# A change to a kernel

A Trainium2 kernel in raw Bass. Each change is traced through the code before it is run; then its result is given, and at the end why.

## The inputs

From the reference program:

~~~python
D_MODEL = 1024
BATCH = 1
SEQ = 512
DEPTH = 2
GRID_W = 64
CTX_LEN = 256
D_MIX = D_MODEL
HEAD_DIM = 64
POOL_GROUPS = 4
POOL_WINDOWS = (2, 4, 8, 16)
POOL_DIM = D_MIX // 4
POOL_GROUP_DIM = POOL_DIM // POOL_GROUPS
NA_HEADS = (D_MIX - POOL_DIM) // 2 // HEAD_DIM
NA_DIM = NA_HEADS * HEAD_DIM
NA_KH = 8
NA_KW = 16
RET_HEADS = (D_MIX - POOL_DIM - NA_DIM) // HEAD_DIM
RET_DIM = RET_HEADS * HEAD_DIM
RET_CHUNK = 128
D_FF = 2816
CONV_W = 3
ROPE_BASE = 10000.0
ROT_QUARTER = HEAD_DIM // 4
EPS = 1e-6
NEG_INF = -1e30
IN_SIZES = (POOL_DIM, NA_DIM, NA_DIM, NA_DIM, RET_DIM, RET_DIM, RET_DIM, RET_DIM)
IN_DIM = sum(IN_SIZES)
SPLIT_POINTS = tuple(int(s) for s in np.cumsum(IN_SIZES)[:-1])
DEPTH_2 = 1
MEM_TOKENS = 256
MLA_HEADS = 8
MLA_NOPE = 64
MLA_ROPE = 32
MLA_V = 64
MLA_Q_RANK = 256
MLA_KV_RANK = 128
Q_BLOCK = 128
HY_WIDTH = D_MODEL - MLA_HEADS * MLA_V
HY_ORDER = 2
HY_DIRS = 2
HY_BANDS = 16
HY_EMB = 1 + 2 * HY_BANDS
HY_FFN = 64
HY_TARGET = 1e-2
OFF_Q = 0
def setup_inputs(seed=0):
    out = dict(first_inputs(seed))
    for name, value in second_inputs(seed + 1).items():
        if name != "x":
            out[name + "_2"] = value
    return out
def setup_inputs(seed=0):
    import zlib
    import numpy as np
    out = dict(_drawn_inputs(seed))
    spreads = {}
    factors = {'norm1_g': 3.088,
     'na_rpb': 8.0,
     'ret_gn_g': 7.065,
     'norm2_g': 2.959,
     'conv_b': 2.903,
     'q_norm_g_2': 3.444,
     'hy_freq_2': 5.769,
     'attn_out_g_2': 3.779,
     'hy_out_g_2': 3.539,
     'cross_norm_g_2': 8.0,
     'mem_norm_g_2': 8.0,
     'ffn_norm_g_2': 2.827,
     'b_route_group_2': 23.953,
     'b_route_expert_2': 14.23,
     'final_norm_g_2': 7.795}
    for name, (base, spread) in spreads.items():
        noise = np.random.default_rng([zlib.crc32(name.encode()), seed]).standard_normal(out[name].shape)
        drawn = base * np.exp(spread * noise) if base else spread * noise
        out[name] = __import__('jax').numpy.asarray(drawn.astype(out[name].dtype))
    for name, factor in factors.items():
        out[name] = (out[name] * factor).astype(out[name].dtype)
    return out
~~~

## The kernel

This version passes the check below. Parts that the changes do not touch are left out, as marked.

~~~python
import contextlib
import dataclasses
import math
import numpy as np
import concourse.bass as bass
from concourse import mybir
from concourse.alu_op_type import AluOpType as ALU
F32 = mybir.dt.float32
F32R = mybir.dt.float32r
ACT = mybir.ActivationFunctionType
AX = mybir.AxisListType.X
P = 128
D = 1024
KT = D // P
S = 512
# ... lines 16 to 18 left out
GRID_W = 64
# ... lines 20 to 29 left out
MLA_HEADS = 8
MEM_HEADS = 4
EXPERTS = 32
# ... lines 33 to 36 left out
NFFT = 2 * S
# ... lines 38 to 44 left out
POOL, NAQ, NAK, RQ, RK, GATE, NAV, RV, NPX = 0, 2, 5, 8, 11, 14, 17, 20, 23
MIXED = (0, 1, 2, 3, 4, 8, 9, 10)
MQ, MKV, MKR, HY = 0, 2, 3, 4
def strip_plan():
    plan = []
# ... lines 50 to 53 left out
    for l in range(DEPTH):
        for c in range(0, NPX * P, 256):
            plan.append((("w_in", l), r(D), feature[c:c + 256]))
        plan += modulation[MOD_FIRST:MOD_SECOND] if l == 0 else modulation[MOD_SECOND:]
        for c in range(0, D, 256):
            plan.append((("w_out", l), r(D), r(c, c + 256)))
        for m in range(FT):
            plan.append((("w_up", l), r(D), np.concatenate([r(m * P, m * P + P), D_FF + r(m * P, m * P + P)])))
        for c in range(0, D, P):
# ... lines 63 to 72 stand in the diff
        for c in range(0, D, 512):
            plan.append((("w_out_2", 0), r(half * 512, half * 512 + 512), r(c, c + 512)))
    for name, cols in (("w_mkv_2", 2 * D), ("w_mq_2", D), ("w_mo_2", D)):
        for c in range(0, cols, 256):
            plan.append(((name, 0), r(D), r(c, c + 256)))
    return plan
# ... lines 79 to 85 left out
class Columns:
    def __init__(self):
        self.at, self.n = {}, 0
    def add(self, name, count):
        self.at[name] = self.n
# ... lines 91 to 131 left out
def constants():
# ... lines 133 to 143 left out
    ang = np.stack([(pos // GRID_W).astype(np.float32)[None, :] * freq[:, None],
                    (pos % GRID_W).astype(np.float32)[None, :] * freq[:, None]]).astype(np.float32)
    within = np.arange(P) % 64
    axis, i = within // 32, within % 16
    a = ang[axis, i]
    sign = np.where(np.arange(P) % 32 < 16, -1.0, 1.0)[:, None]
    out["rope"] = np.concatenate([np.cos(a), sign * np.sin(a)], axis=1)
    i = np.arange(P)[None, :]
    out["ramp"] = np.concatenate([np.maximum(i - p, 0), np.maximum(p - i, 0), i == p, np.broadcast_to(i + 1, (P, P)),
# ... lines 153 to 166 stand in the diff
        return 2 * np.pi * (np.asarray(n)[:, None] * np.asarray(k)[None, :] % (2 * NFFT)) / NFFT
    n, low = TOKENS_BY_PARITY, np.concatenate([2 * np.arange(P), 2 * np.arange(P) + 1])
    weight = np.where(low == 0, 1.0, 2.0) / NFFT
    cos, sin = np.cos(angle(n, low)) * weight, np.sin(angle(n, low)) * weight
    sin[256:, 0] = np.sin(angle(n[256:], [256]))[:, 0] * 2.0 / NFFT
    taps = [tiled(m) for m in (cos, sin)]
# ... lines 173 to 182 left out
    ang = (np.float32(2.0 * math.pi) * tt[:, None] * bands[None, :] / np.float32(S)).astype(np.float32)
# ... lines 184 to 219 left out
    for i, ((name, l), rows, cols) in enumerate(PLAN):
# ... lines 221 to 241 left out
class Signal:
    def __init__(self, nc, name):
        self.sem = nc.alloc_semaphore(name)
        self.base = self.n = 0
    def up(self, by=1):
        self.n += by
        return self.sem
    def at(self, k):
        return self.base + k
# ... lines 251 to 255 left out
def settle(engine, instruction, signal):
    instruction.then_inc(signal.up(), 1)
    engine.wait_ge(signal.sem, signal.now())
class Unit:
    def __init__(self, need, weight, tiles, partitions, width, rows=None, first=0, onto=False, carry=False):
        self.need, self.weight, self.tiles, self.rows, self.onto, self.carry = need, weight, tiles, rows, onto, carry
        self.partitions, self.width, self.first = partitions, width, first
        self.pieces = [(a, b) for a, b in ((first, min(first + width, 512)), (512, first + width)) if a < b]
class Deferred:
    def __init__(self, b, l, which, need_ctx, squares, rstd, rooms, stream_first=False):
        self.b, self.l, self.which = b, l, which
        self.first = 0 if need_ctx else CTX
        self.width = T if need_ctx else S
        self.squares, self.rstd = tiles_in(self.width, squares)[0:4], rstd[:, 0:self.width]
        self.rooms = rooms
        self.segments = [(0, S, CTX - self.first, 0)] + ([(S, T, 0, 1)] if need_ctx else [])
        if stream_first:
            self.segments = [(0, S, 0, 0), (S, T, S, 1)]
        self.area, self.offset = b.ps[:, 3072:4096], self.first
        shift = 0 if which == 0 else 3 * KT
        self.shift = lambda k: b.mods[:, l, :, shift + k]
# ... lines 277 to 289 left out
    def square(self, act, k):
# ... lines 291 to 293 left out
        dst = self.squares[0] if k == 0 else self.squares[1 + (k - 1) % 3]
        act.activation(dst, self.b.h[:, k, 0:self.width], ACT.Square).then_inc(squared.up(), 1)
# ... lines 296 to 321 left out
    def root(self, act, area):
        summed, rooted = self.b.sig("summed"), self.b.sig("rooted")
        act.wait_ge(summed.sem, summed.at(1))
        act.activation(self.rstd, area[:, 0:self.width], ACT.Sqrt, scale=1.0 / D, bias=EPS).then_inc(rooted.up(), 1)
# ... lines 326 to 343 left out
class FilterFeatures:
    def __init__(self, b):
        self.b = b
        self.h = tiles_in(S, b.big[:, 16384:17408])
        b.features = self.h[1]
        self.steps = b.h[0:64, 0:2, S:T]
        self.done, self.ready, self.sined = b.sig("features_done"), b.sig("reduced"), b.sig("sined")
# ... lines 351 to 368 left out
    def on_scalar(self, act, i):
# ... lines 370 to 372 left out
            decay = b.work[:, 8192:10240]
            act.activation(decay, decay, ACT.Abs)
        if i in (3, 6):
            n = i // 6
# ... lines 377 to 393 stand in the diff
        self.low_x = [b.rounded(b.p2[:, m, :]) for m in (MQ, MQ + 1, MKV)]
    def q(self, h):
        return self.b.big[:, 12288 + h * S:12288 + (h + 1) * S]
    def k(self, h):
        room = (0, 3, 6, 9, 1, 4, 7, 10)[h]
        return self.b.xn[:, room * S:(room + 1) * S]
    def v(self, t):
# ... lines 401 to 418 stand in the diff
            else:
                mm = pe.matmul(self.place(n), x[2][:, h * P:(h + 1) * P], w[1][:, 512:1024], start=i == 0, stop=i == 2)
        mm.then_inc(self.done.up(), 1)
# ... lines 422 to 432 stand in the diff
        if kind == "k" and h == 4:
# ... lines 434 to 451 stand in the diff
            dve.tensor_copy(self.k(turn - 1)[64:96, :], self.b.p2[64:96, MKR, :])
class PairNorm:
    offset = 0
    def __init__(self, b, rooms, totals, passing, rstd, first_rstd):
        self.b, self.rooms, self.totals, self.passing, self.rstd, self.first_rstd = b, rooms, totals, passing, rstd, first_rstd
        self.areas = [b.bank(6), b.bank(7)]
# ... lines 458 to 465 left out
    def on_scalar(self, act):
        b = self.b
        squared, added, varied, rooted = b.sig("squared"), b.sig("squares_added"), b.sig("varied"), b.sig("rooted")
        for n in range(2 * KT):
# ... lines 470 to 472 left out
            dst = self.totals[which] if k == 0 else self.passing[which]
            act.activation(dst, b.x[:, k, :], ACT.Square, scale=b.v("final_g", k) if which else 1.0).then_inc(squared.up(), 1)
# ... lines 475 to 499 left out
        settle(dve, dve.scalar_tensor_tensor(out=self.rstd, in0=self.areas[1], scalar=1.0 / D, in1=self.rstd, op0=ALU.mult, op1=ALU.add), varied)
# ... lines 501 to 506 left out
class OutputNorm:
    offset = 0
    def __init__(self, b, rooms, root):
        self.b, self.rooms, self.root = b, rooms, root
# ... lines 511 to 529 left out
class MemoryNorm:
    offset = 0
    def __init__(self, b, rooms, memory, squares, rstd, token_rstd):
        self.b, self.rooms, self.memory, self.squares, self.rstd, self.token_rstd = b, rooms, memory, squares, rstd, token_rstd
        self.areas = [b.bank(7, 256), b.bank(6)]
        self.token_area = b.bank(7)[:, 256:258]
# ... lines 536 to 577 left out
class ModulationProducts:
    def __init__(self, b, first, count, bank, partial, resident=None, turn=1):
        self.b, self.first, self.count, self.partial, self.resident = b, first, count, partial, resident
        assert count <= 16
        self.partial_ps, self.sums_ps = bank[:, 0:256], bank[:, 256:512]
        self.copied, self.summed, self.turn = b.sig("partial_copied"), b.sig("partial_summed"), turn
# ... lines 584 to 590 left out
        at = 2 * n
# ... lines 592 to 601 left out
    def copy(self, act):
        act.wait_ge(self.b.done.sem, self.end)
        act.activation(self.partial, self.partial_ps, ACT.Copy).then_inc(self.copied.up(), 1)
    def sum(self, pe):
        pe.wait_ge(self.copied.sem, self.copied.at(self.turn))
# ... lines 607 to 609 left out
    def finish(self, dve, gained=None):
        b, vstep = self.b, self.b.sig("vector_step")
        dve.wait_ge(self.summed.sem, self.summed.at(self.turn))
        ps = self.sums_ps[:, 0:64].rearrange("p (t n s) -> p n t s", t=2, s=2)
# ... lines 614 to 627 left out
class Builder:
    def __init__(self, nc, t, out):
# ... lines 630 to 649 left out
        self.work = alloc("work", 10872, twin=True)
        self.ps = nc.alloc_psum_tensor("ps", [P, 4096], F32)[:, :]
        self.ident = self.base[:, 0:P]
        self.ones = self.base[:, P:2 * P]
# ... lines 654 to 668 left out
        self.ramp, self.ramp_landed = self.work[:, 9728:10370], nc.alloc_semaphore("ramp_landed")
        self.hyena_landed = nc.alloc_semaphore("hyena_landed")
        self.landed = [nc.alloc_semaphore(f"strip_landed_{i}") for i in range(RING)]
        self.done = self.sig("product_done")
        self.joined = None
    def sig(self, name):
        if name not in self.signals:
            self.signals[name] = Signal(self.nc, name)
        return self.signals[name]
# ... lines 678 to 692 left out
    def v(self, name, i=0, n=1):
        a = VEC[name] + i
        return self.vec[:, a:a + n]
    def bank(self, b, width=512, rows=P, first=0):
        return self.ps[first:first + rows, b * 512:b * 512 + width]
# ... lines 698 to 700 left out
    def load_strips(self, sp, most=RING):
# ... lines 702 to 720 left out
    def split_ahead(self, count, first=None):
        views = []
        first = len(self.freed_at) if first is None else first
# ... lines 724 to 755 left out
        done, taken = self.done, self.sig("taken_by_vector")
    def project(self, units, strips, finish, sources, banks_each=1, prefetch=None, deferred=None, add=None, gpsimd=None,
                early=None, following_strip=False, loads=None, following_halves=False, after=None, beside=None, tiles_ahead=0, waiting=(0, 0),
                add_from=0, late=range(0), arrive=None, release=None):
        first = len(self.freed_at)
        done, taken = self.done, self.sig("taken_by_vector")
# ... lines 762 to 771 left out
        def place(i):
            a = (i % slots) * banks_each * 512 + units[i].first
            return self.ps[0:units[i].partitions, a:a + units[i].width]
# ... lines 775 to 798 left out
        with self.stage() as block:
            @block.tensor
            def _(pe):
                seen_strips, seen_tiles = 0, 0
                self.keep_multiplying(pe, self.bank(7), waiting[0])
                for i, u in enumerate(units):
# ... lines 805 to 812 left out
                    for j, tile in enumerate(u.tiles):
# ... lines 814 to 824 left out
                        for n, (w, x) in enumerate(passes):
                            weight = u.weight(w, j)
# ... lines 827 to 898 left out
    def attention(self, heads, nq, width, depth, q, k, v, outs, scale, tmp, modulation=None, prefetch=None, ahead=0, normed_pairs=None, paired=None,
# ... lines 900 to 902 left out
        exped, normed, turned = self.sig("exponentials"), self.sig("normalised"), self.sig("turned")
        copied, valued, stored = self.sig("turned_copied"), self.sig("valued"), self.sig("stored")
        vstep = self.sig("vector_step")
        n_out = len(outs(0))
        units = heads * nq
# ... lines 908 to 1093 left out
        done, evicted, shifted, vstep = self.done, self.sig("taken_by_vector"), self.sig("tile_shifted"), self.sig("vector_step")
# ... lines 1095 to 1099 left out
        finish, add = self.input_finish(0, deferred)
# ... lines 1101 to 1105 left out
        place = lambda i: self.ps[:, i * 1024:(i + 1) * 1024]
# ... lines 1107 to 1251 left out
        px, whole, rstd = self.px, self.whole(l), deferred.rstd
# ... lines 1253 to 1279 left out
        finish, add = self.input_finish(l, deferred)
        begun = 0 if l else 4
        units = [Unit([(m - begun) // 2], halves(m), range(KT), P, T + 2 if whole[m] else S + 2, first=0 if whole[m] else CTX) for m in range(begun, NPX)]
# ... lines 1283 to 1337 left out
        values_turned, values_copied, table_landed = self.sig("values_turned"), self.sig("values_copied"), self.sig("table_landed")
        turning = [self.bank(2 + n, 384) for n in range(4)]
        exchange = self.xn[:, 5888:6016]
# ... lines 1341 to 1343 left out
        first, end = (MOD_FIRST, MOD_CONTEXT) if l == 0 else (MOD_SECOND, MOD_STRIPS)
# ... lines 1345 to 1348 left out
        turned, copied, valued, stored = self.sig("turned"), self.sig("turned_copied"), self.sig("valued"), self.sig("stored")
        vstep, zeroed = self.sig("vector_step"), self.sig("zeroed")
        units, ahead = 12, 4
        bias_in = [self.sig(f"bias_landed_{i}") for i in range(ahead)]
        pbuf = [a.rearrange("p (e k) -> p e k", e=2) for a in tiles_in(1024, w[:, 0:3072], self.high[0][:, 0:1024])]
        cos, sin = self.rope_table[:, 0:S], self.rope_table[:, S:2 * S]
        rotated = self.sig("rotated")
# ... lines 1356 to 1412 left out
                def exchange_rows(i):
                    n = 15 + i
                    pe.wait_ge(values_copied.sem, values_copied.at(n - 3))
                    pe.matmul(self.bank(2 + n % 4), exchange, px[:, RQ + i, 0:S], start=True, stop=True).then_inc(values_turned.up(), 1)
# ... lines 1417 to 1495 left out
                def rotate(step):
                    i, part = divmod(step, 3)
                    tile, swapped = px[:, RQ + i, 0:S], px[:, NAV + i, 0:S]
                    if part == 0:
                        dve.tensor_tensor(swapped, swapped, sin, ALU.mult).then_inc(rotated.up(), 1)
                    elif part == 1:
                        dve.tensor_tensor(tile, tile, cos, ALU.mult).then_inc(rotated.up(), 1)
                    else:
                        dve.wait_ge(rotated.sem, rotated.at(2 * i + 2))
                        dve.tensor_tensor(tile, tile, swapped, ALU.add)
# ... lines 1506 to 1571 left out
        copied, pool_evicted, stored, stepped = self.sig("turned_copied"), self.sig("pool_evicted"), self.sig("stored"), self.sig("vector_step")
# ... lines 1573 to 1599 left out
        at = [0]
# ... lines 1601 to 1606 left out
        table = self.ramp
# ... lines 1608 to 1611 left out
        at[0] = 1560
# ... lines 1613 to 1617 left out
        sq, rstd = [px[:, NAK + i, :] for i in range(2)], [px[:, NAK + 2, :], px[:, NAV + 2, :]]
# ... lines 1619 to 1623 left out
        turned, decayed, updated = self.sig("turned"), self.sig("keys_decayed"), self.sig("state_updates")
        carried, queried = self.sig("states_carried"), self.sig("queries_decayed")
        weighed, valued, stored = self.sig("weighed"), self.sig("valued"), self.sig("stored")
        squared, varied, rooted, gated = self.sig("squared"), self.sig("varied"), self.sig("rooted"), self.sig("gated")
# ... lines 1628 to 1849 left out
        units = [Unit([m // 2], halves(m), range(KT), P, width) for m in range(KT)]
# ... lines 1851 to 1866 left out
        self.project(units, 4, finish, banks_each=2, prefetch=prefetch, add=add, gpsimd=gpsimd, after=after,
                     following_strip=bool(next_sources), following_halves=bool(next_sources), tiles_ahead=tiles_ahead, waiting=waiting,
                     sources=[(src(k)[:, 0:width], room) for k, room in zip(range(KT), rooms or tiles_in(width, self.work))])
# ... lines 1870 to 1878 left out
    def ffn_up(self, l, need_ctx, deferred):
# ... lines 1880 to 1891 left out
        done, evicted, shifted, convolved = self.sig("product_done"), self.sig("scaled"), self.sig("shifted"), self.sig("convolved")
        silued, zeroed, vstep, gated = self.sig("silued"), self.sig("zeroed"), self.sig("vector_step"), self.sig("gated")
# ... lines 1894 to 1898 left out
        first = len(self.freed_at)
# ... lines 1900 to 1936 left out
        with self.stage() as block:
# ... lines 1938 to 2022 left out
            def _(dve):
# ... lines 2024 to 2027 left out
                def evict(i, c):
                    ps = products[i % 2][c]
# ... lines 2030 to 2034 left out
                def convolve(i, c):
# ... lines 2036 to 2038 left out
                    if i >= 2:
                        dve.wait_ge(gated.sem, gated.at(len(runs) * (i - 1)))
# ... lines 2041 to 2043 left out
                def gate(i):
                    dve.wait_ge(silued.sem, silued.at(i + 1))
                    dve.wait_ge(convolved.sem, convolved.at(2 * i + 2))
                    for a, b, o, at, s in runs:
                        o -= 1
                        dve.tensor_tensor(g[:, i, a:b], cv[:, i % 2, 0, o:o + b - a], cv[:, i % 2, 1, o:o + b - a], ALU.mult).then_inc(gated.up(), 1)
# ... lines 2050 to 2088 left out
    def ffn_down(self, l, need_ctx):
        width = T if need_ctx else S
        g, segments = self.g, self.gates(l, 5, need_ctx)
        units = [Unit([2 * m, 2 * m + 1], lambda w, j: w[j // 11].rearrange("p (k c) -> p k c", k=FT // 2)[:, j % 11, :], range(FT), P, width)
                 for m in range(KT)]
# ... lines 2094 to 2111 left out
        def release(act, k):
            if k == tiles_ahead:
                act.wait_ge(left.done, left.all_done)
                act.wait_ge(left.gated, left.all_gated)
# ... lines 2116 to 2123 left out
        first = len(self.freed_at)
# ... lines 2125 to 2162 left out
        settle(eng, eng.scalar_tensor_tensor(out=arg, in0=k, scalar=-two_pi_hi, in1=arg, op0=ALU.mult, op1=ALU.add), vstep)
        settle(eng, eng.scalar_tensor_tensor(out=arg, in0=k, scalar=-two_pi_lo, in1=arg, op0=ALU.mult, op1=ALU.add), vstep)
# ... lines 2165 to 2168 left out
    def load_filter_inputs(self, sp, n):
        w = self.work
        dst, src = ((w[0:65, 6144:8192], self.t["filter"]), (w[:, 8192:10240], self.t["decay"]), (w[:, 0:2048], self.t["dft"][:, 0:2048]))[n]
        sp.dma_start(dst, src).then_inc(self.hyena_landed, 16)
# ... lines 2173 to 2175 left out
    def hyena_filters(self):
# ... lines 2177 to 2182 left out
        norm, next_high = self.pair_norm, self.sig("next_high")
        h = self.features
        ex = [self.xn[:, 1536 + i * S:1536 + (i + 1) * S] for i in range(2)]
        done, vstep = self.sig("product_done"), self.sig("vector_step")
# ... lines 2187 to 2189 left out
        units = [(o, t, d) for o in range(2) for t in range(4) for d in range(2)]
        column = lambda o, d: slice((2 * o + d) * S, (2 * o + d + 1) * S)
        with self.stage() as block:
# ... lines 2193 to 2265 left out
            def _(act):
# ... lines 2267 to 2270 left out
                for k in range(PAIRED_AHEAD):
                    if k == 3:
                        act.wait_ge(multiplied.sem, multiplied.at(16))
                    norm.high(act, k).then_inc(next_high.up(), 1)
                for o in range(2):
                    for m in range(2):
# ... lines 2277 to 2279 left out
                        for table in range(2):
                            ins = act.activation(odd[m][table], self.bank(4 * m + 2 * table + 1), ACT.Copy)
                        ins.then_inc(odd_copied.up(), 1)
    def second_projection(self):
        p2, norm = self.bigs(0, 16, S), self.pair_norm
        self.p2 = p2
# ... lines 2286 to 2296 stand in the diff
            t = i - HY
            if 1 <= t <= CONVOLVED_AHEAD:
                act.wait_ge(conv.sem, conv.at(t))
                act.activation(p2[:, HY + t - 1, :], rooms[(t - 1) % 3], ACT.Copy)
            if 0 <= t < CONVOLVED_AHEAD:
# ... lines 2302 to 2312 left out
        self.project(units, 8, finish, sources=norm.rooms, deferred=norm, tiles_ahead=PAIRED_AHEAD, add=add, after=after, waiting=(0, 1),
                     add_from=HY)
    def convolve_centre(self, act, i, out):
        src, weight, bias = self.p2[:, HY + i, :], self.v("hy_cw", 12 + i), self.v("hy_cb", i)
# ... lines 2317 to 2319 left out
        src, before, after = self.p2[:, HY + i, :], self.v("hy_cw", i), self.v("hy_cw", 24 + i)
        dve.scalar_tensor_tensor(out=c[:, 1:256], in0=src[:, 0:255], scalar=before, in1=c[:, 1:256], op0=ALU.mult, op1=ALU.add)
        settle(dve, dve.scalar_tensor_tensor(out=c[:, 256:512], in0=src[:, 255:511][:, ::-1], scalar=before, in1=c[:, 256:512],
                                             op0=ALU.mult, op1=ALU.add), self.sig("vector_step"))
# ... lines 2324 to 2333 left out
    def hyena(self):
        p2, u = self.p2, self.xns(4, 3 * S)
# ... lines 2336 to 2339 left out
        done, vstep, conv, turned = self.sig("product_done"), self.sig("vector_step"), self.sig("convolved"), self.sig("turned")
        copied, centre, skip_in = self.sig("copied"), self.sig("centred"), self.sig("inputs_landed")
# ... lines 2342 to 2346 left out
        turns = (0, 1, 2, 3, 8, 9, 4, 5, 10, 11, 6, 7)
# ... lines 2348 to 2354 left out
        fold_done, filtered, gated = self.sig("folded"), self.sig("filtered"), self.sig("gated")
# ... lines 2356 to 2358 left out
        gated_at = {0: 1, 2: 2, 1: 3, 3: 4}
        ss, rs = self.small[:, 0:4], self.small[:, 4:8]
        views = self.split_ahead(2)
        self.ahead = 0
# ... lines 2363 to 2377 stand in the diff
            def _(dve):
                def weigh(o, n):
                    m, sp = order[o][n], self.spectra[:, o]
                    dve.wait_ge(done.sem, done.at(8 * o + 2 * n + 2))
# ... lines 2382 to 2387 left out
                def gate(o, j):
# ... lines 2389 to 2398 left out
                    for t, tile in ((j, near), (j + 2, far)):
                        dve.wait_ge(vstep.sem, vstep.now() - (t == j))
                        dve.tensor_tensor(z[t], tile, u[:, t, o * S:(o + 1) * S], ALU.mult).then_inc(gated.up(), 1)
# ... lines 2402 to 2404 left out
                dve.wait_ge(copied.sem, copied.at(z_turned))
# ... lines 2406 to 2408 left out
                for o in range(2):
# ... lines 2410 to 2426 left out
                    for j in range(2):
                        gate(o, j)
                        if o == 0:
                            dve.wait_ge(gated.sem, gated.at(2 * j + 2))
                            for d, op in ((0, ALU.add), (1, ALU.subtract)):
# ... lines 2432 to 2445 stand in the diff
                for n, i in enumerate(turns):
                    if i >= CONVOLVED_AHEAD:
                        pe.wait_ge(conv.sem, conv.at(i - CONVOLVED_AHEAD + 1))
                    if n >= 4:
                        pe.wait_ge(copied.sem, copied.at(n - 3))
# ... lines 2451 to 2453 left out
                    mm.then_inc(turned.up(), 1)
# ... lines 2455 to 2458 left out
                for o in range(2):
# ... lines 2460 to 2467 left out
                    for n, m in enumerate(order[o]):
                        if o == 0 and n == 2:
                            pe.wait_ge(copied.sem, copied.at(12))
# ... lines 2471 to 2479 left out
                    for n, m in enumerate(order[o]):
# ... lines 2481 to 2491 left out
                        if n == 0:
                            pe.wait_ge(weighed.sem, weighed.at(4 * o + 3))
                            if o == 0:
                                pe.wait_ge(squared.sem, squared.at(3))
                                for i, tiles in enumerate(latent):
                                    for t in tiles:
                                        mm = pe.matmul(self.bank(i), self.ones, latent_squares[t], start=t == tiles[0], stop=t == tiles[-1])
                                mm.then_inc(summed.up(), 1)
                            else:
                                self.keep_multiplying(pe, self.bank(4), 3)
                pe.wait_ge(filtered.sem, filtered.at(4))
# ... lines 2503 to 2510 stand in the diff
                pe.wait_ge(gated.sem, gated.at(8))
# ... lines 2512 to 2518 stand in the diff
                for i in range(4):
                    for t in (1, 3):
# ... lines 2521 to 2530 stand in the diff
            def _(act):
                for i in range(CONVOLVED_AHEAD, 12):
                    self.convolve_centre(act, i, cv[i % 4]).then_inc(centre.up(), 1)
                for n, i in enumerate(turns):
                    act.wait_ge(turned.sem, turned.at(n + 1))
                    act.activation(u[:, :, i * P:(i + 1) * P], self.bank(n % 4).rearrange("p (t c) -> p t c", t=4), ACT.Copy).then_inc(copied.up(), 1)
                for m in latents:
                    act.activation(latent_squares[m], p2[:, m, :], ACT.Square).then_inc(squared.up(), 1)
# ... lines 2539 to 2541 left out
                act.wait_ge(gated.sem, gated.at(4))
                self.high_ahead(act, views)
                for i, m in enumerate(latents):
                    act.wait_ge(gained.sem, gained.at(i + 1))
                    self.split_high(act, p2[:, m, :], self.latent_high[i]).then_inc(next_high.up(), 1)
                for j in range(2):
                    for n in (2 * j, 2 * j + 1) if j == 0 else (3, 4):
                        latent_inputs.copy(act, n)
                    for n, t in enumerate((j, j + 2)):
                        act.wait_ge(gated.sem, gated.at(4 + gated_at[t]))
# ... lines 2552 to 2556 left out
                    for n, t in enumerate((0, 2) if j == 0 else (1,)):
                        act.activation(z[t], z[t], ACT.Copy, scale=rs[:, 2 * j + n:2 * j + n + 1]).then_inc(normed.up(), 1)
                for n in range(6, 8):
                    latent_inputs.copy(act, n)
                for i in (0, 2):
                    act.wait_ge(turned.sem, turned.at(12 + i + 1))
# ... lines 2563 to 2568 left out
            def _(pool):
# ... lines 2570 to 2583 left out
                pool.wait_ge(table_landed.sem, table_landed.at(16))
                for turn in range(MLA_HEADS + 1):
                    latent_inputs.multiply_cosines(pool, turn)
    def latent_attention(self):
        mix, inputs = self.mix, self.latent_inputs
        def rows(h):
# ... lines 2590 to 2602 left out
    def load_memory(self, sp):
        self.memory, self.memory_landed = self.bigs(0, KT, 256), self.nc.alloc_semaphore("memory_landed")
# ... lines 2605 to 2608 left out
        units = [Unit([m // 4], half_strip(m), range(4), P, S, carry=True) for m in range(KT)]
# ... lines 2610 to 2640 left out
        self.project(units, 4, finish, sources=rooms, deferred=OutputNorm(self, rooms, w[:, 7168:7680]), add=square, gpsimd=add_squares,
                     following_strip=True, after=after, tiles_ahead=4, waiting=(0, 2))
# ... lines 2643 to 2647 left out
    def memory_attention(self):
        norm, w = self.memory_norm, self.work
        (memory_rstd, stream_rstd), token_rstd = norm.rstd, norm.token_rstd
        keys, v, q, o = self.bigs(4096, KT, 256), self.bigs(6144, 2, D), self.bigs(8192, KT, S), self.bigs(12288, KT, S)
        units, dst = [], []
# ... lines 2653 to 2687 left out
        def prefetch(sp):
            for dst, src in ((self.route_weights, self.t["route"]), (self.counting, self.t["counting"]), (self.last_gain, self.t["last_gain"])):
                sp.dma_start(dst, src).then_inc(landed.up(16), 16)
# ... lines 2691 to 2716 left out
    def route(self):
# ... lines 2718 to 2728 left out
        e_in, one_1, one_2, rest, weight = take(4, 8), take(4, 8), take(4, 8), take(4, 8), take(4, 8)
        self.comb, chosen_1, chosen_2, chosen, ranked_at = take(4, 32), take(4, 32), take(4, 32), take(4, 32), take(4, 32)
        comb = self.comb
        top, total, v1, v2, p1, p2, m, rstd = (take(4) for _ in range(8))
# ... lines 2733 to 2742 left out
        turned, token_copied, stored = self.sig("turned"), self.sig("gated"), self.sig("outputs_stored")
# ... lines 2744 to 2975 left out
class Finish:
    def __init__(self, b):
        self.b = b
        self.rows = b.big[:, 8192:16384].rearrange("p (e t c) -> p e t c", e=2, t=4)
        self.y = b.xn[:, 0:4 * D].rearrange("p (t c) -> p t c", t=4)
        self.squares = [b.big[:, i * D:(i + 1) * D] for i in range(2)]
        self.total, self.root = b.small[:, 0:4], b.small[:, 4:8]
        self.paired, self.spread, self.summed, self.squared = b.sig("rows_added"), b.sig("valued"), b.sig("summed"), b.sig("squared")
        self.rooted, self.inverted, self.normalised, self.out_stored = b.sig("rooted"), b.sig("vector_step"), b.sig("normalised"), b.sig("outputs_stored")
# ... lines 2985 to 3032 left out
    def __init__(self, b):
        self.b, nc = b, b.nc
        self.xn = b.xns(KT, S)
        big = b.big
        self.gu = [big[:, e * 6144:e * 6144 + 4096].rearrange("p (k c) -> p k c", k=KT) for e in range(2)]
        self.dn = [big[:, e * 6144 + 4096:(e + 1) * 6144].rearrange("p (k c) -> p k c", k=2) for e in range(2)]
        self.comb = [big[:, 12288 + i * S:12288 + (i + 1) * S] for i in range(2)]
        self.act_t = [big[:, 13312 + i * S:13312 + (i + 1) * S] for i in range(2)]
        self.hidden = [b.work[:, i * S:(i + 1) * S] for i in range(4)]
        self.gu_landed = [nc.alloc_semaphore(f"dense_gate_up_landed_{i}") for i in range(2)]
        self.dn_landed = [nc.alloc_semaphore(f"dense_down_landed_{i}") for i in range(2)]
        self.comb_landed = [nc.alloc_semaphore(f"combine_landed_{i}") for i in range(2)]
        self.cleared = b.sig("zeroed")
        self.rstd, self.comb_t = b.work[:, 2048:2560], b.work[:, 2560:3072]
        (self.summed, self.rooted, self.inverted, self.normed, self.comb_turned, self.comb_copied, self.comb_stored) = (
            nc.alloc_semaphore("dense_" + n) for n in ("summed", "rooted", "inverted", "normed", "combine_turned", "combine_copied", "combine_stored"))
        sparse = b.sparse
        self.up_done, self.silued, self.hidden_done, self.down_done = sparse.up_done, sparse.silued, sparse.hidden_done, sparse.down_done
        self.added, self.weighed = nc.alloc_semaphore("dense_added"), nc.alloc_semaphore("dense_silu_weighed")
# ... lines 3052 to 3159 left out
class SparseExperts:
    pairs = EXPERTS // 2
    def __init__(self, b):
        self.b, nc = b, b.nc
        big, ring, xn, w = b.big, b.ring, b.xn, b.work
        self.gu_at = [big[:, i * 4096:(i + 1) * 4096] for i in range(4)] + [xn[:, 0:4096], w[:, 4096:8192]]
        self.dn_at = [ring[:, i * 2048:(i + 1) * 2048] for i in range(4)] + [xn[:, 4096:6144], w[:, 8192:10240]]
        self.gu = [a.rearrange("p (k c) -> p k c", k=KT) for a in self.gu_at]
        self.dn = [a.rearrange("p (k c) -> p k c", k=2) for a in self.dn_at]
        self.rows = [ring[:, 8192:9216], ring[:, 9216:10240]]
        self.rows_t = w[:, 0:D].rearrange("p (k s) -> p k s", k=KT)
        self.silu_t, self.hidden = w[:, D:D + 256], w[:, D + 256:D + 512]
        self.hidden_t = w[:, D + 512:D + 768].rearrange("p (k s) -> p k s", k=2)
        self.result = [w[:, 2048:3072], w[:, 3072:4096]]
        self.out_dram = nc.dram_tensor("token_results", [2 * S, D], F32, kind="Internal").ap()
        self.gu_landed = [nc.alloc_semaphore(f"gate_up_landed_{i}") for i in range(6)]
        self.gu_rest_landed = [nc.alloc_semaphore(f"gate_up_rest_landed_{i}") for i in range(6)]
        self.up_half_done = nc.alloc_semaphore("sparse_up_half_done")
        self.dn_landed = [nc.alloc_semaphore(f"down_landed_{i}") for i in range(6)]
        self.gathered = [nc.alloc_semaphore(f"rows_gathered_{i}") for i in range(2)]
        self.stored = [nc.alloc_semaphore(f"rows_stored_{i}") for i in range(2)]
        (self.rows_turned, self.rows_copied, self.up_done, self.silued, self.hidden_done, self.hidden_turned,
         self.hidden_copied, self.down_done, self.result_done, self.takes_made, self.nothing) = (nc.alloc_semaphore("sparse_" + n) for n in (
             "rows_turned", "rows_copied", "up_done", "silu_done", "hidden_done", "hidden_turned", "hidden_copied",
             "down_done", "result_done", "takes_made", "nothing"))
        self.last_half_done, self.last_ready = nc.alloc_semaphore("sparse_last_half_done"), nc.alloc_semaphore("last_rows_ready")
        self.shares_landed = [nc.alloc_semaphore(f"shares_landed_{t}") for t in range(4)]
# ... lines 3187 to 3336 left out
~~~

## The check

Each version is built for the chip and then run in the instruction-level simulator with its race detector on. The run must end, and the outputs must be finite and agree with the reference within bounds. A version can fail by a data race, a semaphore race, a deadlock, NaN or inf, wrong values, a read of memory that it has not written, or a refusal by the build. The simulator fills memory that was never written with NaN and refuses most reads of bytes that still belong to an earlier tile.

## Change 1, to the kernel above

~~~diff
--- before.py
+++ after.py
@@ -63,10 +63,11 @@
             for half in range(2):
                 plan.append((("w_down", l), r(half * 1408, half * 1408 + 1408), r(c, c + P)))
     plan.append((("w_in_2", 0), r(D), r(0, 256)))
-    plan.append((("w_in_2", 0), r(D), r(256, 416)))
+    half_swapped = np.concatenate([16 + r(16), r(16)])
+    plan.append((("w_in_2", 0), r(D), np.concatenate([r(256, 416), 384 + half_swapped])))
     for c in range(0, 1536, 256):
         plan.append((("w_in_2", 0), r(D), 416 + r(c, c + 256)))
-    plan.append((("w_uq_2", 0), r(256), r(768)))
+    plan.append((("w_uq_2", 0), r(256), np.concatenate([h * 96 + np.concatenate([r(96), 64 + half_swapped]) for h in range(MLA_HEADS)])))
     nope = np.concatenate([h * 128 + r(64) for h in range(MLA_HEADS)])
     plan.append((("w_ukv_2", 0), r(128), np.concatenate([nope, nope + 64])))
     for half in (1, 0):
@@ -153,14 +154,10 @@
                                   np.broadcast_to(P - i, (P, P)), P - 1 - p, p], axis=1)
     ang = (pos.astype(np.float32)[None, :] * freq[:, None]).astype(np.float32)
     ang = ang[np.arange(32) % 16]
-    c96 = np.ones((P, S), f)
-    s96 = np.zeros((P, S), f)
-    c96[64:96], s96[64:96] = np.cos(ang), np.sin(ang)
-    swap = np.zeros((P, P), f)
-    for q in range(64, 96):
-        first = q < 80
-        swap[q + 16 if first else q - 16, q] = -1.0 if first else 1.0
-    out["rope96"] = np.concatenate([c96, s96, swap], axis=1)
+    rope = np.zeros((P, S), f)
+    rope[64:96] = np.cos(ang)
+    rope[96:128] = np.where(np.arange(32) < 16, -1.0, 1.0)[:, None] * np.sin(ang)
+    out["latent_rope"] = rope
     def tiled(m):
         return m.reshape(-1, P, m.shape[1]).transpose(1, 0, 2).reshape(P, -1)
     def angle(n, k):
@@ -377,17 +374,16 @@
             act.wait_ge(self.ready.sem, self.ready.at(n + 1))
             act.activation(self.h[n][0:64, :], self.h[n][0:64, :], ACT.Sin).then_inc(self.sined.up(), 1)
 class LatentInputs:
-    def __init__(self, b, copied_before, turned, all_turned, gated):
+    def __init__(self, b, done_before, copied_before, turned, all_turned, gated):
         self.b, self.first = b, len(b.freed_at)
         b.latent_inputs = self
-        self.copied_before, self.turned, self.all_turned, self.gated = copied_before, turned, all_turned, gated
-        self.done, self.copied, self.exchanged = b.done, b.sig("copied"), b.sig("rows_exchanged")
+        self.done_before, self.copied_before, self.turned, self.all_turned, self.gated = done_before, copied_before, turned, all_turned, gated
+        self.done, self.copied = b.done, b.sig("copied")
         self.sines_taken, self.cosines_taken, self.rotated = b.sig("sines_taken"), b.sig("cosines_taken"), b.sig("rotated")
         self.units = [(kind, h) for h in range(MLA_HEADS) for kind in "qk"] + [("v", t) for t in range(4)]
         self.ends = []
-        table = b.latent_table
-        self.cos, self.sin, self.exchange = table[:, 0:S], table[:, S:2 * S], table[:, 2 * S:2 * S + P]
-        self.sines = [b.work[0:96, 3 * S + i * S:3 * S + (i + 1) * S] for i in range(2)]
+        self.cos, self.sin = b.latent_table[64:96, :], b.latent_table[96:128, :]
+        self.sines = [b.work[64:96, 3 * S + i * S:3 * S + (i + 1) * S] for i in range(2)]
         self.high_w = [b.rounded(b.high_of(self.first + s)) for s in range(2)]
         self.low_w = [b.rounded(b.ring[:, (self.first + s) % RING * STRIP:(self.first + s) % RING * STRIP + WIDTH[self.first + s]]) for s in range(2)]
         self.high_x = [b.rounded(a) for a in b.latent_high]
@@ -401,18 +397,22 @@
         return self.b.xn[:, (3 * t + 2) * S:(3 * t + 3) * S]
     def place(self, n):
         kind, h = self.units[n]
-        return self.b.bank(4 + n % 3)[0:{"q": 96, "k": 64, "v": P}[kind], :]
-    def turned_tile(self, turn):
-        return self.q(turn - 1)[0:96, :] if turn else self.b.p2[0:96, MKR, :]
+        return self.b.bank(4 + n % 4)[0:{"q": P, "k": 64, "v": P}[kind], :]
+    def turned_rows(self, turn):
+        return self.q(turn - 1)[64:96, :] if turn else self.b.p2[64:96, MKR, :]
+    def swapped_rows(self, turn):
+        return self.place(2 * turn - 2)[96:128, :] if turn else self.b.p2[96:128, MKR, :]
     def product(self, pe, n):
         kind, h = self.units[n]
-        if n >= 3:
-            pe.wait_ge(self.copied.sem, self.copied.at(self.copied_before + n - 2))
+        if n >= 4:
+            pe.wait_ge(self.copied.sem, self.copied.at(self.copied_before + n - 3))
+            if self.units[n - 4][0] == "q":
+                pe.wait_ge(self.sines_taken.sem, self.sines_taken.at(self.units[n - 4][1] + 2))
         passes = [(self.high_w, self.low_x), (self.high_w, self.high_x), (self.low_w, self.high_x)]
         for i, (w, x) in enumerate(passes):
             if kind == "q":
                 for j in range(2):
-                    weight = w[0].rearrange("p (k c) -> p k c", k=2)[:, j, h * 96:(h + 1) * 96]
+                    weight = w[0].rearrange("p (k c) -> p k c", k=2)[:, j, h * P:(h + 1) * P]
                     mm = pe.matmul(self.place(n), weight, x[j], start=i == 0 and j == 0, stop=i == 2 and j == 1)
             elif kind == "k":
                 mm = pe.matmul(self.place(n), w[1][:, h * 64:(h + 1) * 64], x[2], start=i == 0, stop=i == 2)
@@ -422,11 +422,6 @@
         self.ends.append(self.done.now())
         if (kind, h) in (("q", MLA_HEADS - 1), ("v", 3)):
             self.b.strips_freed(1)
-    def exchange_rows(self, pe, turn):
-        if turn >= 1:
-            pe.wait_ge(self.copied.sem, self.copied.at(self.copied_before + 2 * turn - 1))
-            pe.wait_ge(self.sines_taken.sem, self.sines_taken.at(turn))
-        pe.matmul(self.b.bank(7)[0:96, :], self.exchange[0:96, 0:96], self.turned_tile(turn), start=True, stop=True).then_inc(self.exchanged.up(), 1)
     def copy(self, act, n):
         kind, h = self.units[n]
         act.wait_ge(self.done.sem, self.ends[n])
@@ -434,18 +429,20 @@
             act.wait_ge(self.gated.sem, self.gated.at(8))
         if (kind, h) == ("v", 0):
             act.wait_ge(self.turned.sem, self.turned.at(self.all_turned))
-        dst = {"q": lambda: self.q(h)[0:96, :], "k": lambda: self.k(h)[0:64, :], "v": lambda: self.v(h)}[kind]()
-        act.activation(dst, self.place(n), ACT.Copy).then_inc(self.copied.up(), 1)
+        dst, rows = {"q": lambda: (self.q(h)[0:96, :], 96), "k": lambda: (self.k(h)[0:64, :], 64), "v": lambda: (self.v(h), P)}[kind]()
+        act.activation(dst, self.place(n)[0:rows, :], ACT.Copy).then_inc(self.copied.up(), 1)
     def multiply_cosines(self, pool, turn):
-        tile = self.turned_tile(turn)
-        pool.wait_ge(self.exchanged.sem, self.exchanged.at(turn + 1))
-        pool.tensor_tensor(tile, tile, self.cos[0:96, :], ALU.mult).then_inc(self.cosines_taken.up(), 1)
+        rows = self.turned_rows(turn)
+        if turn:
+            pool.wait_ge(self.copied.sem, self.copied.at(self.copied_before + 2 * turn - 1))
+        pool.tensor_tensor(rows, rows, self.cos, ALU.mult).then_inc(self.cosines_taken.up(), 1)
     def rotate(self, dve, turn):
-        tile, sines = self.turned_tile(turn), self.sines[turn % 2]
-        dve.wait_ge(self.exchanged.sem, self.exchanged.at(turn + 1))
-        settle(dve, dve.tensor_tensor(sines, self.b.bank(7)[0:96, :], self.sin[0:96, :], ALU.mult), self.sines_taken)
+        rows, sines = self.turned_rows(turn), self.sines[turn % 2]
+        if turn:
+            dve.wait_ge(self.done.sem, self.done.at(self.done_before + 2 * turn - 1))
+        settle(dve, dve.tensor_tensor(sines, self.swapped_rows(turn), self.sin, ALU.mult), self.sines_taken)
         dve.wait_ge(self.cosines_taken.sem, self.cosines_taken.at(turn + 1))
-        dve.tensor_tensor(tile, tile, sines, ALU.add).then_inc(self.rotated.up(), 1)
+        dve.tensor_tensor(rows, rows, sines, ALU.add).then_inc(self.rotated.up(), 1)
         if turn == 1:
             dve.wait_ge(self.rotated.sem, self.rotated.at(1))
         if turn >= 1:
@@ -2286,11 +2283,10 @@
         units = []
         for m in range(16):
             s = m // 2 if m < 2 else (1 if m < 4 else 2 + (m - 4) // 2)
-            o, n = (64, 96) if m == MKR else (0 if m == MKV else (m % 2) * P, P)
+            o, n = (64, P) if m == MKR else (0 if m == MKV else (m % 2) * P, P)
             units.append(Unit([s], lambda w, j, o=o, n=n: w[0].rearrange("p (k c) -> p k c", k=KT)[:, j, o:o + n], range(KT), n, S))
         def finish(eng, i, ps):
-            n = 96 if i == MKR else P
-            return eng.tensor_tensor(p2[0:n, i, :], ps, norm.rstd[0:n, :], ALU.mult)
+            return eng.tensor_tensor(p2[:, i, :], ps, norm.rstd, ALU.mult)
         rooms = [self.xn[:, a:a + S] for a in (4096, 5120, 5632)]
         centre, conv = self.sig("centred"), self.sig("convolved")
         def add(act, i):
@@ -2363,15 +2359,15 @@
         strip_high, strip_low = self.sig("strip_high"), self.sig("strip_low")
         next_high, lows_made, table_landed = self.sig("next_high"), self.sig("low_parts_made"), self.sig("table_landed")
         self.latent_high = tiles_in(S, self.work[:, 0:3 * S])
-        self.latent_table = self.work[:, 8192:9344]
-        latent_inputs = LatentInputs(self, len(turns), turned, len(turns) + 4, gated)
+        self.latent_table = self.work[:, 8192:8704]
+        latent_inputs = LatentInputs(self, 16, len(turns), turned, len(turns) + 4, gated)
         with self.stage() as block:
             @block.sync
             def _(sp):
                 sp.dma_start(skip, self.t["skip"]).then_inc(skip_in.up(16), 16)
                 sp.wait_ge(skipped.sem, skipped.at(8))
                 sp.wait_ge(gained.sem, gained.at(3))
-                sp.dma_start(self.latent_table, self.t["rope96"]).then_inc(table_landed.up(16), 16)
+                sp.dma_start(self.latent_table, self.t["latent_rope"]).then_inc(table_landed.up(16), 16)
                 sp.wait_ge(table_landed.sem, table_landed.at(16))
                 self.load_strips(sp)
             @block.vector
@@ -2432,14 +2428,15 @@
                                 dve.tensor_tensor(folded[d][j], z[j], z[j + 2], op).then_inc(fold_done.up(), 1)
                 dve.wait_ge(table_landed.sem, table_landed.at(16))
                 latent_inputs.rotate(dve, 0)
+                latent_inputs.rotate(dve, 1)
                 dve.wait_ge(rooted.sem, rooted.at(4))
                 dve.tensor_scalar(z[3], z[3], rs[:, 3:4], None, ALU.mult).then_inc(normed.up(), 1)
-                latent_inputs.rotate(dve, 1)
+                latent_inputs.rotate(dve, 2)
                 for i in (1, 3):
                     dve.wait_ge(turned.sem, turned.at(12 + i + 1))
                     dve.tensor_scalar(self.mix[:, 4 + i, 0:256], self.bank(i)[:, 0:256], self.v("hyout_g", i), None, ALU.mult)
                     dve.tensor_scalar(self.mix[:, 4 + i, 256:512], self.bank(i)[:, 256:512][:, ::-1], self.v("hyout_g", i), None, ALU.mult)
-                for turn in range(2, MLA_HEADS + 1):
+                for turn in range(3, MLA_HEADS + 1):
                     latent_inputs.rotate(dve, turn)
             @block.tensor
             def _(pe):
@@ -2503,8 +2500,6 @@
                 pe.wait_ge(strip_low.sem, strip_low.at(2))
                 pe.wait_ge(lows_made.sem, lows_made.at(3))
                 pe.wait_ge(gained.sem, gained.at(3))
-                pe.wait_ge(table_landed.sem, table_landed.at(16))
-                latent_inputs.exchange_rows(pe, 0)
                 for n in range(6):
                     latent_inputs.product(pe, n)
                 pe.wait_ge(normed.sem, normed.at(2))
@@ -2512,7 +2507,6 @@
                 for i in range(4):
                     for t in (0, 2):
                         pe.transpose(self.bank(i)[:, t * P:(t + 1) * P], z[t][:, i * P:(i + 1) * P], self.ident)
-                latent_inputs.exchange_rows(pe, 1)
                 for n in range(6, 8):
                     latent_inputs.product(pe, n)
                 pe.wait_ge(normed.sem, normed.at(4))
@@ -2521,10 +2515,6 @@
                         mm = pe.transpose(self.bank(i)[:, t * P:(t + 1) * P], z[t][:, i * P:(i + 1) * P], self.ident)
                     mm.then_inc(turned.up(), 1)
                 for n in range(8, 20):
-                    if n % 2 == 0 or n >= 16:
-                        turn = n // 2 - 2 if n < 16 else n - 10
-                        if turn <= MLA_HEADS:
-                            latent_inputs.exchange_rows(pe, turn)
                     latent_inputs.product(pe, n)
                 self.keep_multiplying(pe, self.bank(0), 3)
             @block.scalar
~~~

### Trace

1. Hunks in order.
 - `strip_plan`: the second `w_in_2` strip becomes 160+32 columns, and `w_uq_2` becomes 8×128 columns.
 - `constants`: `rope96` [128,1152] becomes `latent_rope` [128,512], with cosines in rows 64–95 and signed sines in rows 96–127.
 - `LatentInputs.__init__`: `done_before` arrives, the exchange matrix goes, and `sines` is `work[64:96, 1536:2560]`.
 - `place`: banks 4–6 become 4–7, q at 128 rows. `product`: the waits change.
 - `exchange_rows` is removed. `copy` takes rows 0:96 of q. `multiply_cosines` and `rotate` work on 32 rows.
 - `second_projection`: unit MKR has 128 rows.
 - `hyena`: table width and DMA, constant 16, rotation order on the vector queue, exchanges gone from the tensor queue.

2. Strip contents. `half_swapped = [16..31, 0..15]`. In the `w_in_2` strip, columns 0–127 are weights 256–383, 128–159 are 384–415, and 160–191 are the swapped copy. With `o, n = (64, P)` the unit takes 64..191. Output rows 64–95 are the rope part and 96–127 its swap. Width is 8×192 = 1536. The `w_uq_2` strip is 2×1024 = 2048, equal to `w_in` strips of 8×256 and to `w_out_2` strips of 4×512. `h * P:(h + 1) * P` over c=1024 ends at 1024 for h=7. The packing code is left out; the widths fit the existing slot size.

3. Arithmetic. The old matrix gave -x[16+i] for the first half and x[i] for the second, times sin. The new one has x[16+i] times -sin, then x[i] times +sin. `ang` is 32×S after `ang[np.arange(32) % 16]`, so each 32-row assignment fits. Rows 96–127 of MKR pass through `norm.rstd` like the others, and `finish` writes all 128 from a 128-partition `ps`. The values agree.

4. Operand legality. `rotate(0)` reads `p2[96:128, MKR]` and `latent_table[96:128]`, both SBUF from partition 96, and writes `sines` at 64. The VectorE page of the Trainium skill asks that two SBUF inputs start in the same quadrant; they do. For turn ≥ 1 one input is PSUM at 96, the other SBUF at 96. The add has rows 64:96 on both sides. The Pool multiply is 64:96 against 64:96, SBUF only. Nothing is refused here.

5. Does 16 match the `done` count at the first latent product? `weigh` waits `done.at(8 * o + 2 * n + 2)`, whose last value is 16 at o=1, n=3; the 8-per-o stride leaves no room for other `done` increments between the two rounds. Increments after the second round would be in left-out lines; `filtered` and `turned` are the names printed for the later work. Product n then brings 16+n+1. Turn t needs product 2t-2, hence 16+2t-1, the printed expression. Turn 1: 17; turn 8: 31 = product 14, q7.

6. Bank reuse. Product n reuses the bank of n-4 and waits `copied_before + n - 3`, that is copies 0..n-4. If n-4 is q with head h, `sines_taken.at(h + 2)` is met by `rotate(h + 1)`, since turn t gives count t+1. n=4: q0, count 2, turn 1. n=10: q3, count 5, turn 4. n=18: q7, count 9, turn 8. Both readers of a q bank are waited for. Product 3 enters bank 7 where `exchange_rows(pe, 0)` used to write after the same `filtered.at(4)` and other waits, so its earlier users are clear.

7. ACT reading rows 0:96 of a q bank while DVE reads 96:128 of it: is that a conflict? The PSUM page of the Trainium skill puts the collision at bank × 32-partition quadrant and reports different quadrants clean. Quadrants 0–2 and 3 are disjoint. Products running meanwhile are in other banks, and transposes use 0–3.

8. Deadlock, first trips. PE issues 0–3 freely; 4 needs copy 0 and `rotate(1)`'s multiply. ACT with j=0 copies 0 and 1. DVE passes `rotate(0)` once the table is in and Pool's turn 0 is done, which no longer needs PE. `rotate(1)` needs done 17; its multiply gives count 2, so product 4 goes. Its add needs Pool turn 1, waiting copied 13, which is copy 0. Product 5 needs copy 1 only.
 Then DVE waits `rooted.at(4)`; ACT's j=1 has copies 3 and 4, both of issued products. Copies 2 and 5 stand in left-out lines; the printed loop order needs them before 6.

9. Middle trips. Product 6 needs count 3 from `rotate(2)`, which sits after `normed` of `z[3]`. That wait hangs on ACT's j=1, served by products 3–5, not by 6. PE's `normed.at(2)` comes from j=0. Product 7 needs copy 3. The odd transposes wait `normed.at(4)`, then `turned` rises. DVE takes i=1,3, then `rotate(3)`. Product 8 needs count 4 from that, and is issued after the `turned` increments. Had `rotate(2)` stayed behind the `turned` waits, product 6 would have hung; the move to `latent_inputs.rotate(dve, 2)` before them closes that.

10. Last trips. Products 16 and 18 wait on turns 7 and 8, whose products 12 and 14 are earlier on the queue. Pool turns t wait copied 12+2t-1, copies 2t-2. ACT's copy of v0 waits `turned`, already complete. No cycle is visible. One hidden condition remains: if Pool's left-out lines ahead of its cosine loop waited on the j=1 norms, product 4 would close a ring through `cosines_taken`. Nothing printed puts such a wait there.

11. Earlier writes. `rotate(0)` lost its order behind PE's exchange, and `rotate(1)` moved ahead of `rooted.at(4)`. `rotate(1)` writes `sines[1]` in work 2048:2560 and `k(0)[64:96]` in xn 0:512. Room 0 is `u[:, 0, 0:S]`, read by `gate(0, 0)` on DVE, whose `gated` increment DVE later waits for, so that read is over. For the work columns, earlier owners are in left-out lines; the table DMA waits `skipped.at(8)` and `gained.at(3)`, and DVE has finished every gate. An ACT scratch for the norms at 2048:2560 is not printed and stays an open risk.

12. In-place rows. Pool multiplies `q[64:96]` after the copy; DVE adds after `cosines_taken.at(turn + 1)`. For turn 0 DVE reads `p2[96:128]` while Pool writes `p2[64:96]`: disjoint. The later k copies read `p2[64:96, MKR]` after `rotated.at(1)`. `sines[turn % 2]` is used by DVE alone, with turn t-1's settled multiply between t-2's add and its rewrite.

13. Removed waits. PE's `table_landed` wait served the exchange matrix only; DVE and Pool keep their own. The `exchanged` signal has no remaining printed user. The new DMA source is [128,512], as is its destination.

14. Weighing. No printed line gives a fault. The riskiest new access is product n overwriting rows 96:128 that DVE still reads; `pe.wait_ge(self.sines_taken.sem, self.sines_taken.at(self.units[n - 4][1] + 2))` closes it. The residual risks are an unseen scratch under `sines[1]` (race) and an unseen Pool wait (deadlock). The forecast is a pass.

Verdict before the run: it passes the check (chance of passing: 73 in 100).

### Result

The version passed the check. It also gave the right result on a Trainium2 chip.

## Why change 1 passed

A near version deadlocked:

~~~text
DeadlockException: Deadlock detected!
simulate(): machine quiescent with 43 timeline(s) still parked — deadlock:
  core 0 I-17155: parked on SemWait { wait: SyncWait { sync_type: semaphore, id: 127, ant_name: Some("rooted"), wait_mode: sem_ge_imm, wait_value: Some(16), wait_reg: None }, receive_overhead_ns: 7 }
  core 0 I-17403: parked on SemWait { wait: SyncWait { sync_type: semaphore, id: 184, ant_name: Some("sines_taken"), wait_mode: sem_ge_imm, wait_value: Some(2), wait_reg: None }, receive_overhead_ns: 29 }
[cut]
~~~

From that version to this one:

~~~diff
--- before.py
+++ after.py
@@ -2429,7 +2429,7 @@
                 dve.wait_ge(table_landed.sem, table_landed.at(16))
                 latent_inputs.rotate(dve, 0)
+                latent_inputs.rotate(dve, 1)
                 dve.wait_ge(rooted.sem, rooted.at(4))
                 dve.tensor_scalar(z[3], z[3], rs[:, 3:4], None, ALU.mult).then_inc(normed.up(), 1)
-                latent_inputs.rotate(dve, 1)
                 latent_inputs.rotate(dve, 2)
                 for i in (1, 3):
~~~

The fragile place is the bank rotation. With `bank(4 + n % 4)`, product 4 overwrites q0's bank, so `product` waits `self.sines_taken.at(self.units[n - 4][1] + 2)`, here count 2, which `rotate(1)` supplies. On the scalar queue the j = 1 copies, products 3 and 4, stand ahead of the step that lets `rooted` reach its fourth value. That step itself is in left-out lines; the message fits it.

In the near version `latent_inputs.rotate(dve, 1)` stood after `dve.wait_ge(rooted.sem, rooted.at(4))`. The ring was then: vector waits `rooted`; scalar must first copy product 4; product 4 waits count 2; count 2 comes from `rotate(1)`, behind the vector wait. The message parks I-17155 on `rooted` at 16 and I-17403 on `sines_taken` at 2, both ends of that ring. The engines and the scalar wait are likely, since the message does not name them.

The passing version issues `rotate(1)` first. It needs product 0, the table and Pool's turns 0 and 1, none of which needs `rooted` in the printed lines. `rotate(2)` may stay behind that wait, because only product 6 needs count 3 and the j = 1 copies ahead of the `rooted` step stop at product 4. The rule comes from the code: a wait must not precede, on its queue, the increment on which it depends.

The trace in hindsight. The forecast was right. Step 8 decided it: it places `rotate(1)` before `rooted.at(4)` and has product 4 wait for count 2, and step 9 places count 3 for product 6. Step 14 ranked the bank overwrite as the riskiest place and did not name the ring that moving `rotate(1)` would close, although step 8 holds its parts. Step 5 rested partly on left-out `done` increments, step 8 on left-out copies 2 and 5, step 10 on Pool's left-out lines, and step 11 on the unseen owners of `sines[1]`. The simulator run settles these for the simulator; the chip run gave the right result, which alone does not exclude a race.

To carry over. When an in-order queue gains a step whose increment frees a PSUM bank for a later product, trace every wait ahead of that step back to its producer, and check that none needs the product that the bank blocks.
